# A change to a kernel

A Trainium2 kernel in raw Bass. Each change is traced through the code before it is run; then its result is given, and at the end why.

## The inputs

From the reference program:

~~~python
D_MODEL = 1024
BATCH = 1
SEQ = 256
DEPTH = 1
CTX_LEN = 256
GRID_W = 64
A_HEADS = 4
A_DK = 128
A_DV = 128
A_KW = A_HEADS * A_DK
A_VW = A_HEADS * A_DV
A_CHUNK = 64
B_GROUPS = 4
B_GW = 128
B_W = B_GROUPS * B_GW
B_CHUNK = 2 * GRID_W
D_FF = -(-8 * D_MODEL // (3 * 256)) * 256
N_MOD = 6
EPS = 1e-6
CTX_STATE_COLS = 2 * A_KW + A_VW
SPLIT_IDX = (A_KW, 2 * A_KW, 2 * A_KW + A_VW, 3 * A_KW + A_VW, 3 * A_KW + 2 * A_VW,
             3 * A_KW + 2 * A_VW + B_W, 3 * A_KW + 2 * A_VW + 2 * B_W,
             3 * A_KW + 2 * A_VW + 2 * B_W + D_MODEL)
IN_COLS = 3 * A_KW + 2 * A_VW + 2 * B_W + 2 * D_MODEL
DEPTH_2 = 2
N_MIXERS = 2
N_SB_LAYERS = (DEPTH_2 + 1) // 2
N_MLA_LAYERS = DEPTH_2 // 2
Q_BLOCK = 128
SB_HEADS = 16
SB_HEAD_DIM = D_MODEL // SB_HEADS
MLA_HEADS = 16
MLA_Q_LORA = 256
MLA_KV_LORA = 128
MLA_NOPE_DIM = 64
MLA_ROPE_DIM = 32
MLA_V_DIM = 64
ROPE_THETA = 10000.0
D_FF_2 = 2816
FFN_RESIDUAL_WEIGHT = 0.5
N_NORMS_PER_LAYER = 6
def setup_inputs(seed=0):
    out = dict(first_inputs(seed))
    for name, value in second_inputs(seed + 1).items():
        if name != "x":
            out[name + "_2"] = value
    return out
def setup_inputs(seed=0):
    import zlib
    import numpy as np
    out = dict(_drawn_inputs(seed))
    spreads = {}
    factors = {'ctx': 4.762,
     'c_ctx': 6.229,
     'b_mod': 3.159,
     'g_norm_a': 2.827,
     'ln_v_g': 5.714,
     'ln_v_b': 36.357,
     'b_s': 3.184,
     'mla_q_norm_2': 3.235}
    for name, (base, spread) in spreads.items():
        noise = np.random.default_rng([zlib.crc32(name.encode()), seed]).standard_normal(out[name].shape)
        drawn = base * np.exp(spread * noise) if base else spread * noise
        out[name] = __import__('jax').numpy.asarray(drawn.astype(out[name].dtype))
    for name, factor in factors.items():
        out[name] = (out[name] * factor).astype(out[name].dtype)
    return out
~~~

## The kernel

This version passes the check below. Parts that the changes do not touch are left out, as marked.

~~~python
from contextlib import ExitStack
import concourse.bass as bass
from concourse import mybir
F32 = mybir.dt.float32
F32R = mybir.dt.float32r
I32 = mybir.dt.int32
ALU = mybir.AluOpType
ACT = mybir.ActivationFunctionType
AX = mybir.AxisListType.X
P = 128
T = 256
D = 1024
# ... lines 13 to 15 left out
SLOTS = 10
# ... lines 17 to 22 left out
PARTS = {"fg": 1, "iin": 4, "vin": 4, "up": 4, "sbv": 4, "mla": 4, "mod": 1, "down": 1, "wo": 1, "sbo": 1, "mlao": 1}
C_ID, C_ONE, C_TRI, C_NEG, C_INV, C_SGN, C_SEL, C_END = 0, 128, 256, 384, 512, 513, 514, 516
S_CC, S_BMOD, S_GMIX, S_GFFN, S_GFIN, S_GNA, S_LBG, S_NG2, S_QN, S_KVN, S_END = (
    0, 16, 64, 72, 80, 88, 89, 105, 201, 203, 204)
# ... lines 27 to 37 stand in the diff
    for v in range(7):
        if v == 2:
            plan += [("sbv", i, 1024) for i in range(8)]
            plan += [("sbqk", i, 1024) for i in range(16)]
            plan += [("sbo", i, 1024) for i in range(8)]
        elif v == 5:
            plan += [("mla", i, 2 * MW) for i in range(4)]
            plan += [("mlakv", i, 1024) for i in range(2)]
            plan += [("mlaq", i, 1024) for i in range(4)]
            plan += [("mlao", i, 1024) for i in range(8)]
        else:
            plan += [("up", UP * FFN[v] + i, 1024) for i in range(UP)]
            plan += [("down", FT * FFN[v] + i, 1024) for i in range(FT)]
    return plan
class Values:
    def __init__(self):
        self.value, self.count, self.sems, self.known = {}, {}, {}, False
    def sig(self, kind, *of):
        n = self.count[kind] = self.count.get(kind, 0) + 1
        assert self.value.setdefault((kind, *of), n) == n, (kind, of)
        return (self.sems.get(kind), 1)
    def at(self, kind, *of):
        return (self.sems[kind], self.value[kind, *of]) if self.known else (None, 0)
# ... lines 61 to 64 left out
class Ring:
    def __init__(self, tiles):
        self.tiles, self.place = tiles, {}
        self.restart()
    def restart(self):
        self.i, self.free, self.held = 0, {}, set()
    def take(self, name, free):
        n = len(self.tiles)
        while self.i % n in self.held:
            self.i += 1
        z, self.i = self.i % n, self.i + 1
        before = self.free.get(z)
        self.place[name], self.free[z] = z, free
        return self.tiles[z], before
    def hold(self, name):
        self.held.add(self.place[name])
    def release(self, name):
        self.held.remove(self.place[name])
    def of(self, name):
        return self.tiles[self.place.get(name, 0)]
# ... lines 85 to 90 left out
class Port:
    def __init__(self, eng):
        self.eng, self.met = eng, {}
    def wait_ge(self, sem, value):
        if sem is not None and self.met.get(sem.num, 0) < value:
            self.met[sem.num] = value
            self.eng.wait_ge(sem, value)
def build(nc, a, out):
    plan = weight_plan()
    chunk = {(kind, i): j for j, (kind, i, _) in enumerate(plan)}
    ctx = ExitStack()
    with ctx:
        base = [nc.sbuf_base]
        def at_(name, shape, off, dt=F32):
            return nc.alloc_sbuf_tensor_at(name, shape, dt, offset=off)
        def fixed(name, cols, dt=F32, shape=None):
            off = (base[0] + 31) // 32 * 32
            base[0] = off + cols * 4
            return at_(name, shape or [P, cols], off, dt)
        def sem(name):
            return ctx.enter_context(nc.semaphore(name))
        CST = fixed("CST", C_END)
        SM = fixed("SM", S_END)
        silc_at = (base[0] + 31) // 32 * 32
        SILC = fixed("SILC", 256, shape=[P, 8, 32])
        MOD = fixed("MOD", 96, shape=[P, 48, 2])
        VEC = fixed("VEC", 64)
        LBV = fixed("LBV", 48)
        STA = at_("STA", [P, 16, 8], silc_at)
# ... lines 120 to 124 left out
        base[0] = slot_at + 8192 * SLOTS
        RAW = [at_(f"RAW{i}", [P, 1024], slot_at + 8192 * i) for i in range(SLOTS)]
        WL = [at_(f"WL{i}", [P, 1024], slot_at + 8192 * i, F32R) for i in range(SLOTS)]
        WH = [at_(f"WH{i}", [P, 1024], slot_at + 8192 * i + 4096, F32R) for i in range(SLOTS)]
        tmp_at = (base[0] + 31) // 32 * 32
        base[0] = tmp_at + 11264
        def tmp(name, kb, cols, n, dt=F32, shape=None):
            return Ring([at_(f"{name}{i}", shape or [P, cols], tmp_at + int(kb * 1024) + i * cols * 4, dt)
                         for i in range(n)])
        RB = [at_(f"RB{i}", [P, T], tmp_at + 1024 * i) for i in range(2)]
        TA = tmp("TA", 7, T, 2)
        SS = at_("SS", [P, 12, P], tmp_at)
# ... lines 137 to 141 left out
        def ph(name, kb, shape, dt=F32):
            return at_(name, shape, PB + int(kb * KB), dt)
        BANK = Ring([ctx.enter_context(nc.psum_tensor(f"PS{i}", [P, 512], F32)) for i in range(8)])
        IDN = CST[:, C_ID:C_ID + 128]
        ONE = CST[:, C_ONE:C_ONE + 128]
# ... lines 147 to 153 left out
        EPS4 = VEC[:, 62:63]
        RAW2 = [at_(f"RAW2_{i}", [P, 2048], slot_at + 8192 * i) for i in range(SLOTS)]
        FIRST = tuple(range(KD))
# ... lines 157 to 165 stand in the diff
        WST = ph("WST", 78, [P, 4, P])
        HH = ph("HH", 0, [P, KD, T], F32R)
        HL = ph("HL", 8, [P, KD, T], F32R)
# ... lines 169 to 181 left out
        OF = ph("OF", 92, [P, 4, T])
        OSQ = ph("OSQ", 56, [P, 2, 512])
        GA = ph("GA", 16, [P, 8, T])
# ... lines 185 to 191 stand in the diff
        PF = ph("PF", 20, [P, 4, T])
        DD = ph("DD", 24, [P, 4, T])
        RM = ph("RM", 28, [P, T])
# ... lines 195 to 213 left out
        XN = Ring([ph(f"XN{i}", 64 + 4 * i, [P, 1024]) for i in range(2)])
        TN = Ring([ph(f"TN{i}", 72 + 2 * i, [P, 512]) for i in range(2)])
# ... lines 216 to 223 left out
        QK = Ring([ph(f"QK{i}", 40 + 2 * i, [P, 2, T]) for i in range(2)])
        AB = Ring([ph(f"AB{i}", 60 + 1.5 * i, [P, 384]) for i in range(4)])
        LNB = Ring([ph(f"LNB{i}", 66 + 1.5 * i, [P, 384]) for i in range(4)])
        SPB = Ring([ph(f"SPB{i}", 72 + 1.5 * i, [P, 384]) for i in range(4)])
        AW = Ring([ph(f"AW{i}", 78 + 1.5 * i, [P, 384]) for i in range(4)])
        NU = ph("NU", 57, [P, 2, P], F32R)
        SPH = Ring([ph(f"SPH{i}", 44 + 1.5 * i, [P, 384], F32R) for i in range(4)])
        SPL = Ring([ph(f"SPL{i}", 50 + 1.5 * i, [P, 384], F32R) for i in range(4)])
# ... lines 232 to 234 left out
        POS, ANG, NN, NM = (ph(n, 66 + i, [P, T], I32 if i == 0 else F32)
                            for i, n in enumerate(("POS", "ANG", "NN", "NM")))
# ... lines 237 to 245 left out
        PX = Ring([ph(f"PX{i}", 8 + 2 * i, [P, 512]) for i in range(4)])
# ... lines 247 to 251 left out
        PT = Ring([ph(f"PT{i}", 88 + 2 * i, [P, 512]) for i in range(3)])
        MX = Ring([ph(f"MX{i}", 94 + i / 32, [P, 4]) for i in range(6)])
        RD = Ring([ph(f"RD{i}", 94.25 + i / 32, [P, 4]) for i in range(4)])
        NRM = ph("NRM", 94.5, [P, 2, 8])
        KRT = ph("KRT", 94.75, [P, 2, 64])
        KD_ = at_("KD_", [P, 4, T], x_at + 12288)
        RINGS = (SPH, SPL, TA, MR, MA, BANK, QK, AB, LNB, SPB, AW, PX, PT, MX, RD, SL, GG, Y, XN, TN)
# ... lines 259 to 278 left out
        sig, at = V.sig, V.at
        used = {}
        slot = [(j + 8) % SLOTS for j in range(len(plan))]
        s_raw = [sem(f"s_raw{i}") for i in range(SLOTS)]
# ... lines 283 to 300 left out
        def bank(name, free):
            tile, before = BANK.take(name, free)
            return tile, after(before)
# ... lines 304 to 309 left out
        def pe_program(pe, e):
# ... lines 311 to 314 left out
            def pair(kind, i, name, free, xh, xl, ready):
# ... lines 316 to 326 left out
                used[chunk[kind, 2 * i]] = used[chunk[kind, 2 * i + 1]] = name
            def gate_step(src, k, *tiles):
# ... lines 329 to 332 left out
                for i in tiles:
                    name = ("fg", src, i)
                    if k == 0:
                        b, empty = bank(name, ("fs", src, i))
                        pe.wait_ge(*empty)
                    b = BANK.of(name)
                    for t in range(2):
                        o_ = b[:, t * T:(t + 1) * T]
                        c = slice(i * 256 + t * P, i * 256 + t * P + P)
# ... lines 342 to 348 left out
                if src:
                    used[chunk["fg", k]] = ("fgk", k) if k < KD - 1 else ("fg", 1, 3)
            def values_part(kind, p, done, blocks):
                w, wl, split = weights(kind, p)
                pe.wait_ge(*split)
                for name, free, xh, xl, t in blocks:
                    if p == 0:
                        o_, empty = bank(name, free)
                        pe.wait_ge(*empty)
                    o_ = BANK.of(name)
                    for y in range(2):
                        k, c = 2 * p + y, slice(y * 512, y * 512 + 512)
# ... lines 361 to 366 left out
                used[chunk[kind, p]] = (done, p) if p < 3 else blocks[-1][0]
            def turned_rows(out_, cols, c0, n):
                for z in range(n):
                    m = e.matmul(out_[:, z * P:(z + 1) * P], cols[:, c0 + z:c0 + z + 1].to_broadcast([P, P]), IDN,
                                 start=True, stop=True)
                return m
            def spread(nm):
                b, empty = bank(("rx", nm), ("act", "rb", nm))
# ... lines 375 to 380 left out
            def mods_finish():
                while rows:
                    i = rows.pop(0)
                    b, empty = bank(("modt", i), ("mod", i))
                    pe.wait_ge(*mr_kept(i))
                    pe.wait_ge(*empty)
                    mr = MR.of(("mr", i))
                    if i // 4 in (2, 5):
                        m = e.matmul(b[:, 0:T], CST[:, C_SEL:C_SEL + 1].to_broadcast([P, P]), mr[:, :],
                                     start=True, stop=True)
                    else:
                        for t in range(2):
# ... lines 393 to 399 stand in the diff
                for k in range(KD):
                    p0 = k % 4 * 32
# ... lines 402 to 416 stand in the diff
                pe.wait_ge(*at("ma", i))
# ... lines 418 to 423 stand in the diff
            spread(0)
            mods_finish()
            for k in range(KD):
# ... lines 427 to 433 left out
                mods_finish()
# ... lines 435 to 441 left out
                gate_step(1, k, *range(4))
            pe.wait_ge(*at("hl", 7))
            pe.wait_ge(*at("hcl", 7))
            for p in range(4):
                values_part("iin", p, "iink", [(("vt", z, t), ("vc", z, t), xh, xl, t)
                                               for z, (xh, xl) in enumerate(((HH, HL), (HCH, HCL))) for t in range(2)])
            for c in range(2):
                pair("win", 6 + c, ("pl", "Q", c), ("plc", "Q", c), HH, HL, at("hl", 7))
            def plain(nm, c, i):
                pair("win", i, ("pl", nm, c), ("plc", nm, c), HH, HL, at("hl", 7))
                mods_finish()
            def vb_part(p):
                values_part("vin", p, "vink", [(("vb", t), ("vbc", t), HH, HL, t) for t in range(2)])
            def gla_scores(dr):
                b, empty = bank(("gs", dr), ("gsc", dr))
# ... lines 457 to 466 left out
                for z in range(2):
                    b, empty = bank(("kt", dr, z), ("ktc", dr, z))
# ... lines 469 to 474 left out
            def gla_states(dr):
                b3 = []
                for z in range(3):
                    b, empty = bank(("gst", dr, z), ("ss", dr, 2, 3))
# ... lines 479 to 482 left out
                for h in range(4):
                    for z, n in enumerate([0, 1, 2] if dr == 0 else [3, 2, 1]):
# ... lines 485 to 489 left out
            def gla_out(dr):
                b2 = []
                for z in range(2):
                    b, empty = bank(("go", dr, z), ("o", dr, z))
# ... lines 494 to 498 left out
                for t in range(2):
                    for h in range(4):
                        hs = slice(h * P, (h + 1) * P)
# ... lines 502 to 507 left out
                            st = S0[:, 4 * dr + h, :] if z == 0 else SS[:, 3 * h + z - 1, :]
                            m = e.matmul(b2[t][p0:p0 + 64, hs], QI[:, h, n * 64:n * 64 + 64], st, start=False,
                                         stop=True, skip_group_check=True)
# ... lines 511 to 518 stand in the diff
                pe.wait_ge(*empty)
                for y in range(4):
                    m = e.transpose(b[:, y * P:(y + 1) * P], Pc[:, 2 * z + y // 2, (y % 2) * P:(y % 2 + 1) * P], IDN)
# ... lines 522 to 524 left out
            for dr in range(2):
                b, empty = bank(("s0", dr), ("s0c", dr))
                pe.wait_ge(*at("kcc", 3))
                pe.wait_ge(*at("vc", 1, 1))
                pe.wait_ge(*empty)
                for h in range(4):
                    for t in range(2):
# ... lines 532 to 551 stand in the diff
            gla_out(1)
            plain("GA", 0, 14)
            plain("GA", 1, 15)
            plain("GA", 2, 16)
            for z in range(2):
                b, empty = bank(("ob", z), ("om", z))
# ... lines 558 to 565 left out
            for g in range(4):
                b, empty = bank(("sg", g), ("sgd", g))
# ... lines 568 to 577 left out
            mods_finish()
            for which, (kind, low) in enumerate((("wpa", "al"), ("wpb", "bl"))):
                xh, xl = AH[:, 4 * which:4 * which + 4, :], AL[:, 4 * which:4 * which + 4, :]
                for c in range(2):
                    for t2 in range(2):
                        name = ("mg", which, c, t2)
                        b, empty = bank(name, ("mgd", "a" if which == 0 else "b", c, t2))
                        pe.wait_ge(*at("dve", low))
                        pe.wait_ge(*empty)
                        for t in range(2):
                            for k in range(4):
                                w, wl, split = weights(kind, 2 * c + k // 2)
                                pe.wait_ge(*split)
                                s = slice(k % 2 * 512 + (2 * t2 + t) * P, k % 2 * 512 + (2 * t2 + t) * P + P)
# ... lines 592 to 594 left out
                    used[chunk[kind, 2 * c]] = used[chunk[kind, 2 * c + 1]] = name
            def turn(b, h, z):
                o_, empty = bank(("xt", b, h, z), ("tn", b, h, z) if b else ("tn1", h) if z else ("tn", 0, h, 1))
# ... lines 598 to 603 left out
            def wide(name, kind, i, h, free, lh, ll, first, last):
                w, wl, split = weights(kind, i)
                pe.wait_ge(*split)
                if first:
                    for n in range(2):
                        o_, empty = bank((*name, h, n), free(n))
                        pe.wait_ge(*empty)
                b2 = [BANK.of((*name, h, n)) for n in range(2)]
                for z, (l, r) in enumerate(((lh, w), (lh, wl), (ll, w))):
# ... lines 613 to 928 left out
        def act_program(ac, e):
            cursor = [0]
            def split(last):
                while cursor[0] <= min(last, len(plan) - 1):
# ... lines 933 to 937 left out
                    ac.wait_ge(s_raw[s], 16 * (j // SLOTS + 1))
                    e.activation(WH[s][:, 0:c], RAW[s][:, 0:c], ACT.Copy).then_inc(*sig("hi", j))
                    cursor[0] += 1
            def split_to(kind, i):
                split(chunk[kind, i if kind == "mod" else 2 * i + 1] + 5)
            def rows_in(n):
                e.dma_start(GROW[n % 2][:, :], a["grow"][n:n + 1, :].to_broadcast([P, D])).then_inc(s_grow[n % 2], 16)
# ... lines 945 to 954 left out
            def halves(k):
                ac.wait_ge(*at("dve", "hn", k))
                e.activation(HH[:, k, :], XF[:, k, :], ACT.Identity, bias=MOD[:, k, 0:1], scale=1.0).then_inc(*sig("hh", k))
            def context_halves(k):
                ac.wait_ge(*at("dve", "hcn", k))
                e.activation(HCH[:, k, :], XC[:, k, :], ACT.Identity, bias=MOD[:, k, 1:2],
                             scale=1.0).then_inc(*sig("hch", k))
            def mod_rows(i):
                mr, before = MR.take(("mr", i), ("modt", i))
                ac.wait_ge(*at("modp", i))
                ac.wait_ge(*after(before))
                e.activation(mr[:, :], BANK.of(("modp", i))[:, 0:T], ACT.Copy).then_inc(*sig("act", "mr", i))
# ... lines 967 to 969 left out
            c2 = SM[:, S_CC:S_CC + 16].rearrange("p (k c) -> p k c", c=2)
# ... lines 971 to 976 left out
            mod_rows(0)
            rows_kept(0)
            for k in range(KD):
                if k:
                    mod_rows(k)
# ... lines 982 to 993 left out
            for src, dst in enumerate((FX, FC)):
# ... lines 995 to 1000 left out
            for src, dst in enumerate((VTX, VTC)):
                for t in range(2):
                    ac.wait_ge(*at("vt", src, t))
                    e.activation(dst[:, t, :], BANK.of(("vt", src, t))[:, :], ACT.Copy).then_inc(*sig("vc", src, t))
# ... lines 1005 to 1011 stand in the diff
                for r in ready:
                    ac.wait_ge(*r)
                e.activation(dst[:, 2 * c:2 * c + 2, :], two(BANK.of(("pl", nm, c))[:, :]),
                             ACT.Copy).then_inc(*sig("plc", nm, c))
                split_to("win", i)
# ... lines 1017 to 1066 left out
            for z in range(4):
                ac.wait_ge(*at("kc", z))
                e.activation(Kc[:, 2 * z:2 * z + 2, :], two(BANK.of(("kc", z))[:, :]),
# ... lines 1070 to 1089 stand in the diff
            gla_scores(1)
            rows_in(1)
            split_to("mod", 19)
# ... lines 1093 to 1123 left out
            split_to("wpa", 0)
# ... lines 1125 to 1237 left out
            def gated(v, j):
                _, z, come = gated_of(v, j)
                ac.wait_ge(s_back[z], come)
# ... lines 1241 to 1296 left out
            for pr in range(10):
                if 1 <= pr <= 8:
# ... lines 1299 to 1308 left out
                    for h in hs:
# ... lines 1310 to 1312 left out
                        e.activation(ln[:, :], AB.of(("ab", h))[:, :], ACT.Ln, bias=ONE[:, 0:1]).then_inc(*sig("ln", h))
# ... lines 1314 to 1332 left out
            e.dma_start(POS[:, :], a["pos"].to_broadcast([P, T])).then_inc(s_pos, 16)
# ... lines 1334 to 1446 left out
        def dve_program(dv, e):
            cursor = [0]
            def split(last):
                while cursor[0] <= min(last, len(plan) - 1):
                    j = cursor[0]
                    if plan[j][0] == "mod":
                        cursor[0] += 1
                        continue
                    s, c = slot[j], plan[j][2]
# ... lines 1456 to 1459 left out
            def split_to(kind, i):
                split(chunk[kind, i if kind == "mod" else 2 * i + 1] + 5)
# ... lines 1462 to 1465 left out
            def mod_added(i):
                dv.wait_ge(*at("modt", i))
                b = BANK.of(("modt", i))
                if i // 4 in (2, 5):
                    n, c = i // 4 // 3, slice(i % 4 * T, i % 4 * T + T)
                    dv.wait_ge(s_grow[n], 16)
                    e.tensor_tensor(GROW[n][:, c], b[:, 0:T], GROW[n][:, c], ALU.add).then_inc(*sig("mod", i))
                else:
                    c0, step = (i, KD) if i in FIRST else (2 * i, 1)
                    e.tensor_tensor(MOD[:, c0:c0 + step + 1:step, :], two(b[:, 0:4]),
                                    SM[:, S_BMOD + c0:S_BMOD + c0 + step + 1:step].unsqueeze(2).to_broadcast([P, 2, 2]),
                                    ALU.add).then_inc(*sig("mod", i))
# ... lines 1478 to 1494 stand in the diff
                dv.wait_ge(*after(before))
                for c in came:
                    dv.wait_ge(*c)
                for k in range(KD):
                    c = slice(k * T, (k + 1) * T)
                    w, o_ = (src[:, :, c], out_[:, :, :]) if wide_ else (src[:, c], out_[:, :])
                    if k == 0:
                        e.tensor_scalar(o_, w, s(k), None, ALU.mult).then_inc(*sig("dve", "ma", i, k))
                        continue
                    dv.wait_ge(*at("dve", "ma", i, k - 1))
                    m = e.scalar_tensor_tensor(o_, w, s(k), o_, ALU.mult, ALU.add)
                    m.then_inc(*(sig("dve", "ma", i, k) if k < KD - 1 else sig("ma", i)))
            def summed(i, n):
                g, c0 = i // 4 // 3, i % 4 * T
# ... lines 1509 to 1514 stand in the diff
                                ALU.add).then_inc(*sig("dve", name, dst, "+"))
                dv.wait_ge(*at("dve", name, dst, "+"))
                e.tensor_tensor(VEC[:, dst:dst + n], VEC[:, dst:dst + n], SM[:, gcol:gcol + n],
                                ALU.mult).then_inc(*sig("dve", name, dst))
            def scaled_x(k):
                mod_added(k)
                dv.wait_ge(*at("mod", k))
                g = SM[:, S_GMIX + k:S_GMIX + k + 1].to_broadcast([P, 2])
                e.scalar_tensor_tensor(VAC[:, k, :], MOD[:, KD + k, :], 1.0, g, ALU.add,
# ... lines 1524 to 1534 left out
            def low(k):
                dv.wait_ge(*at("hh", k))
                e.scalar_tensor_tensor(HL[:, k, :], XF[:, k, :], MOD[:, k, 0:1], HH[:, k, :].bitcast(F32), ALU.add,
                                       ALU.subtract).then_inc(*sig("hl", k))
            def context_low(k):
                dv.wait_ge(*at("hch", k))
                e.scalar_tensor_tensor(HCL[:, k, :], XC[:, k, :], MOD[:, k, 1:2], HCH[:, k, :].bitcast(F32), ALU.add,
# ... lines 1542 to 1547 left out
            g0, g1 = SM[:, S_LBG:S_LBG + 8], SM[:, S_LBG + 8:S_LBG + 16]
# ... lines 1549 to 1553 left out
            e.tensor_tensor(L(0), L(1), L(2), ALU.add).then_inc(*sig("dve", "lb", 2))
# ... lines 1555 to 1559 left out
            e.tensor_scalar(L(5), L(4), -1.0, 1.0, ALU.mult, ALU.add).then_inc(*sig("dve", "lb", 5))
# ... lines 1561 to 1581 left out
            for src, dst in enumerate((FX, FC)):
                for c in range(4):
                    dv.wait_ge(*at("fs", src, c))
                    for t in range(2):
                        i = 2 * c + t
                        e.tensor_scalar(dst[:, i, :], dst[:, i, :], OMLB(i), LB(i), ALU.mult,
                                        ALU.add).then_inc(*sig("fm", src, i))
                split(14 + src)
            split(chunk["iin", 3] + 5)
            for i in EARLY:
                sums(i, MA, ME[i], lambda k: SILC[:, k, 0:1], (s_mod[i // 2], 48), at("act", "silc"))
                dv.wait_ge(*at("ma", i))
            e.tensor_copy(VEC[:, 0:KD], SILC[:, :, 0]).then_inc(*sig("dve", "silc"))
            dv.wait_ge(*at("act", "ln c"))
            for i in range(8):
                e.tensor_tensor_scan(Pc[:, i, :], ONE[:, 0:1].to_broadcast([P, T]), Lc[:, i, :], 0.0, ALU.mult,
                                     ALU.add).then_inc(*sig("dve", "pcs", i))
            split_to("win", 6)
            for i in range(4):
                dv.wait_ge(*at("dve", "pcs", i))
                e.tensor_scalar(Pc[:, i, :], Pc[:, i, :], -1.0, Pc[:, i, T - 1:T], ALU.mult,
                                ALU.add).then_inc(*sig("dve", "pcr", i))
            dv.wait_ge(*at("dve", "pcs", 7))
            e.tensor_tensor(Pc[:, 4:8, :], Pc[:, 4:8, :], Lc[:, 4:8, :], ALU.subtract).then_inc(*sig("dve", "pcr", 4))
# ... lines 1606 to 1609 left out
            def plain(i):
                mods_finish()
                split_to("win", i)
# ... lines 1613 to 1618 left out
            def gla_sums(dr):
                F = FX[:, 4 * dr:4 * dr + 4, :]
                dv.wait_ge(*at("lg", dr))
                e.tensor_scalar(F, F, -1.0, 1.0, ALU.mult, ALU.add).then_inc(*sig("dve", "k1", dr))
# ... lines 1623 to 1625 left out
                for h in range(4):
                    e.tensor_tensor_scan(PF[:, h, :], RM[:, :], LG[:, h, :], 0.0, ALU.mult,
                                         ALU.add).then_inc(*sig("pf", dr, h))
# ... lines 1629 to 1658 left out
            def gla_states(dr):
# ... lines 1660 to 1665 left out
                for z, n in enumerate([0, 1, 2] if dr == 0 else [3, 2, 1]):
                    for h in range(4):
# ... lines 1668 to 1671 left out
                        e.scalar_tensor_tensor(SS[:, 3 * h + z, :], prev, AV[:, 4 * h + n:4 * h + n + 1], b[:, c:c + P],
                                               ALU.mult, ALU.add).then_inc(*sig("ss", dr, z, h))
            def gla_out(dr):
                dv.wait_ge(*at("go", dr))
                for t in range(2):
                    b = BANK.of(("go", dr, t))
                    if dr == 0:
                        e.tensor_copy(O[:, t, :], b[:, :]).then_inc(*sig("o", 0, t))
                    else:
                        dv.wait_ge(*at("o", 0, t))
# ... lines 1682 to 1712 stand in the diff
            gla_out(1)
            eight = lambda v: v[:, :, :].rearrange("p a (b c) -> p (a b) c", c=P)
            dv.wait_ge(*at("act", "gv"))
# ... lines 1716 to 1721 left out
            e.tensor_reduce(ST[:, 40:48], eight(OSQ), AX, ALU.add).then_inc(*sig("dve", "on"))
# ... lines 1723 to 1726 left out
            for t in range(2):
# ... lines 1728 to 1732 left out
                e.tensor_tensor(GV[:, t, :], GV[:, t, :], ROW[:, 1, :], ALU.add).then_inc(*sig("dve", "lnv", t, 2))
# ... lines 1734 to 1743 left out
            for z in range(2):
                dv.wait_ge(*at("ob", z))
                e.scalar_tensor_tensor(OF[:, 2 * z:2 * z + 2, :], two(BANK.of(("ob", z))[:, :]), SM[:, S_GNA:S_GNA + 1],
# ... lines 1747 to 1752 left out
            for g in range(4):
# ... lines 1754 to 1756 left out
                e.tensor_tensor(two(ta[:, :]), two(BANK.of(("sg", g))[:, 0:T]),
                                ROW[:, 2, g * P:(g + 1) * P].unsqueeze(1).to_broadcast([P, 2, P]),
                                ALU.add).then_inc(*sig("sgd", g))
# ... lines 1760 to 1769 left out
            mods_finish()
# ... lines 1771 to 1776 left out
            def merged(c, t2):
# ... lines 1778 to 1783 left out
                e.tensor_tensor(MG[:, mt:mt + 2, :], MG[:, mt:mt + 2, :], GB[:, mt:mt + 2, :],
                                ALU.add).then_inc(*sig("mgd", "s", c, t2))
# ... lines 1786 to 1803 left out
            def updates(b, h):
                (banks, end), (grow, come) = block_end(b, h), rows_of(b)
                dv.wait_ge(*end)
                dv.wait_ge(*come)
                if b < 2:
                    dv.wait_ge(*at("mod", 23 if b else 10))
# ... lines 1810 to 1816 left out
            def added(b, h):
                if b < 2:
                    dv.wait_ge(s_x, 16)
                    for n in (1, 0):
                        x = X[:, h, n * 512:(n + 1) * 512]
                        dv.wait_ge(*at("y", b, h, n))
                        e.tensor_tensor(x, x, Y.of(("y", b, h, n))[:, :], ALU.add).then_inc(*sig("xa", b, h, n))
            def sum_of(b, h):
                sta = STA[:, 2 * b + h, :]
                if b >= 2:
                    dv.wait_ge(*at("sq", b, h, 1))
                    e.tensor_tensor(sta[:, 2:3], sta[:, 0:1], sta[:, 1:2], ALU.add).then_inc(*sig("rr", b, h, "sum"))
# ... lines 1829 to 1981 left out
            def gated(v, j):
                _, z, come = gated_of(v, j)
                dv.wait_ge(s_back[z], come)
# ... lines 1985 to 2010 left out
            def angles():
# ... lines 2012 to 2016 left out
                e.tensor_scalar(NN[:, :], ANG[:, :], 0.15915494309189535, 12582912.0, ALU.mult,
                                ALU.add).then_inc(*sig("dve", "ang", 2))
                dv.wait_ge(*at("dve", "ang", 2))
                e.tensor_scalar(NM[:, :], NN[:, :], 12582912.0, None, ALU.subtract).then_inc(*sig("dve", "ang", 3))
                for z, c in enumerate((6.28125, 0.0019340515136718750, 1.2556659146e-06)):
                    dv.wait_ge(*at("dve", "ang", 3 + z))
                    e.scalar_tensor_tensor(ANG[:, :], NM[:, :], -c, ANG[:, :], ALU.mult,
                                           ALU.add).then_inc(*sig("dve", "ang", 4 + z))
# ... lines 2025 to 2043 left out
            e.tensor_scalar(NU[:, 1, :], ONE, -1.0, None, ALU.mult).then_inc(*sig("dve", "nu"))
# ... lines 2045 to 2051 left out
            for pr in range(10):
                if 1 <= pr <= 8:
                    for h in (2 * pr - 2, 2 * pr - 1):
# ... lines 2055 to 2057 left out
                        e.scalar_tensor_tensor(sp[:, :], BANK.of(("sbs", h))[:, 0:384], 0.0, LNB.of(("ln", h))[:, :],
                                               ALU.max, ALU.add).then_inc(*sig("sp_", h))
# ... lines 2060 to 2081 left out
            def latents(h):
# ... lines 2083 to 2094 left out
                e.tensor_tensor(four(CN[:, h, 384:512]), KRT[:, h, 0:32].unsqueeze(1).to_broadcast([P, 4, 32]),
                                KRT[:, h, 32:64].unsqueeze(1).to_broadcast([P, 4, 32]),
                                ALU.add).then_inc(*sig("cn", h, 3))
            def latents_gained(h):
# ... lines 2099 to 2101 left out
                e.tensor_tensor(cg[:, 0:384].rearrange("p (a b) -> p a b", a=3),
                                BANK.of(("ct", h))[:, 0:384].rearrange("p (a b) -> p a b", a=3),
                                bc(SM[:, S_QN:S_QN + 3], P), ALU.mult).then_inc(*sig("cg", h))
# ... lines 2105 to 2190 left out
        def pool_program(po, e):
# ... lines 2192 to 2194 left out
            for dr in range(2):
                s = 1 if dr == 0 else -1
                po.wait_ge(*at("gsc", dr))
                for z, p0 in enumerate((0, 64)):
                    causal(SC[p0:p0 + 64, :, :].rearrange("p h (a b) -> p (h a) b", a=2), s, [[0, 8], [s, 64]],
                           ALU.is_ge).then_inc(*sig("gm", dr, z))
            for pr in range(1, 9):
                for h in (2 * pr - 2, 2 * pr - 1):
                    po.wait_ge(*at("sp_", h))
                    for z, o in enumerate((0, 256)):
                        causal(SPB.of(("sp_", h))[:, o:o + P], 1, [[1, P]], ALU.is_gt).then_inc(*sig("spm", h, z))
                for h in (2 * pr - 2, 2 * pr - 1):
                    po.wait_ge(*at("aw", h))
                    for z, o in enumerate((0, 256)):
                        causal(AW.of(("aw", h))[:, o:o + P], 1, [[1, P]], ALU.is_gt).then_inc(*sig("awm", h, z))
        def sp_program(sp, e):
            e.dma_start(SM[:, :], a["small"]).then_inc(s_const, 16)
            e.dma_start(CST[:, :], a["cst"]).then_inc(s_const, 16)
            def modulation(*chunks):
                for i in chunks:
                    e.dma_start(MC[i][:, :], a["mod"][i]).then_inc(s_mod[i], 16)
            def weights(j):
                kind, i, cols = plan[j]
                if j >= SLOTS:
                    sp.wait_ge(*at(*used[j - SLOTS]))
                elif j >= 2:
                    sp.wait_ge(*at("modp", FIRST[j - 2]))
                n = PARTS.get(kind, 2)
                src = a[kind][i // n - (4 if kind == "win" else 0)][:, i % n * cols:(i % n + 1) * cols]
                dst = RAW2[slot[j]] if kind == "mod" else RAW[slot[j]]
                e.dma_start(dst[:, 0:cols], src).then_inc(s_raw[slot[j]], 16)
# ... lines 2226 to 2240 left out
            def gated_back(v, j):
                n, z, come = gated_of(v, j)
                sp.wait_ge(s_laid[z], come)
# ... lines 2244 to 2247 left out
            def early(i, *free):
                for f in free:
                    sp.wait_ge(*f)
                for z in range(2):
                    e.dma_start(ME[i][:, z, :], a["mod"][i + z]).then_inc(s_mod[i // 2], 16)
            def late(n):
                if n:
                    sp.wait_ge(*at("ma", LATE[n - 1]))
                e.dma_start(MLT[:, :], a["mod"][LATE[n]]).then_inc(s_mod[0], 16)
            for j in range(KD, len(plan)):
                weights(j)
                if j == 9:
# ... lines 2260 to 2265 stand in the diff
                    p = i % UP if kind == "up" else UP + i % FT
                    v = tuple(FFN)[f]
                    if v == 0 and 18 <= p < UP + 6 and p % 8 == 2:
                        late((p - 18) // 8)
# ... lines 2270 to 2383 left out
~~~

## The check

Each version is built for the chip and then run in the instruction-level simulator with its race detector on. The run must end, and the outputs must be finite and agree with the reference within bounds. A version can fail by a data race, a semaphore race, a deadlock, NaN or inf, wrong values, a read of memory that it has not written, or a refusal by the build. The simulator fills memory that was never written with NaN and refuses most reads of bytes that still belong to an earlier tile.

## Change 1, to the kernel above

~~~diff
--- before.py
+++ after.py
@@ -27,11 +27,9 @@
 def weight_plan():
     plan = [("fg", k, 1024) for k in range(KD)] + [("iin", i, 1024) for i in range(4)]
     plan += [("win", i, 1024) for i in range(12, 16)] + [("vin", i, 1024) for i in range(4)]
-    nxt = 12
+    late = {10: (14,), 11: (15, 16), 12: (17,), 13: (18, 19)}
     for i in range(10, 22):
-        n = 2 if i < 14 else 0
-        plan += [("mod", nxt + z, 2048) for z in range(n)]
-        nxt += n
+        plan += [("mod", n, 2048) for n in late.get(i, ())]
         plan += [("win", 2 * i + z, 1024) for z in range(2)]
     plan += [("wpa", i, 1024) for i in range(4)] + [("wpb", i, 1024) for i in range(4)]
     plan += [("wo", i, 1024) for i in range(8)]
@@ -157,9 +155,10 @@
         MC = {i: at_(f"MC{i}", [P, 2048], slot_at + 8192 * z) for z, i in enumerate(FIRST)}
         XC = ph("XC", 80, [P, KD, T])
         MR = Ring([at_(f"MR{i}", [P, T], tmp_at + 9216 + 1024 * i) for i in range(2)])
-        EARLY = (8, 10)
+        EARLY = (8, 10, 12)
         ME = {8: ph("ME0", 64, [P, 2, 2048]), 10: ph("ME1", 80, [P, 2, 2048])}
-        MA = Ring([ph(f"MA{i}", 60 + 2 * i, [P, 2, T]) for i in range(2)])
+        ME[12] = ME[8]
+        MA = Ring([ph(f"MA{i}", kb, [P, 2, T]) for i, kb in enumerate((60, 62, 80))])
         LATE = (20, 21, 22, 23)
         MLT = ph("MLT", 88, [P, 2048])
         ROW = ph("ROW", 72, [P, 3, 512])
@@ -185,7 +184,7 @@
         GB = ph("GB", 24, [P, 8, T])
         OG = ph("OG", 40, [P, 4, T])
         UU = ph("UU", 44, [P, 4, T])
-        Lc = ph("Lc", 64, [P, 8, T])
+        Lc = at_("Lc", [P, 8, T], tmp_at)
         Pc = ph("Pc", 88, [P, 8, T])
         Kc = ph("Kc", 80, [P, 8, T])
         LG = ph("LG", 16, [P, 4, T])
@@ -393,7 +392,7 @@
                             m = e.matmul(b[:, 2 * t:2 * t + 2], mr[:, t * P:(t + 1) * P],
                                          CST[:, C_SEL:C_SEL + 2], start=True, stop=True)
                     m.then_inc(*sig("modt", i))
-            def mod_chunk(i, w, come):
+            def mod_chunk(i, w, come, finish=True):
                 b, empty = bank(("modp", i), ("act", "mr", i) if i in FIRST else ("mr", i))
                 pe.wait_ge(*come)
                 pe.wait_ge(*empty)
@@ -402,15 +401,15 @@
                     m = e.matmul(b[p0:p0 + 32, 0:T], SILC[:, k, :], w[:, k * T:(k + 1) * T], start=(k < 4),
                                  stop=(k >= 4), skip_group_check=True)
                 m.then_inc(*sig("modp", i))
-                mods_finish()
+                if finish:
+                    mods_finish()
                 rows.append(i)
             def mod_first(i):
                 mod_chunk(i, MC[i], (s_mod[i], 16))
-            def mods(*chunks):
-                for i in chunks:
-                    j = chunk["mod", i]
-                    mod_chunk(i, RAW2[slot[j]], (s_raw[slot[j]], 16 * (j // SLOTS + 1)))
-                    used[j] = ("modp", i)
+            def mods(i, finish=True):
+                j = chunk["mod", i]
+                mod_chunk(i, RAW2[slot[j]], (s_raw[slot[j]], 16 * (j // SLOTS + 1)), finish)
+                used[j] = ("modp", i)
             def summed_rows(i, ring, n):
                 b, empty = bank(("modt", i), ("mod", i))
                 ma = ring.of(("ma", i))
@@ -418,6 +417,16 @@
                 pe.wait_ge(*empty)
                 e.matmul(b[:, 0:n], ONE, ma[:, :, :] if n > T else ma[:, :], start=True,
                          stop=True).then_inc(*sig("modt", i))
+            def summed_columns(i):
+                b, empty = bank(("modt", i), ("mod", i))
+                ma = MA.of(("ma", i))
+                pe.wait_ge(*at("ma", i))
+                pe.wait_ge(*empty)
+                for z in range(2):
+                    for t in range(2):
+                        c = 2 * (2 * z + t)
+                        m = e.matmul(b[:, c:c + 2], ma[:, z, t * P:(t + 1) * P], ONE[:, 0:2], start=True, stop=True)
+                m.then_inc(*sig("modt", i))
             pe.wait_ge(*CONST)
             pe.wait_ge(*at("act", "silc"))
             mod_first(0)
@@ -511,8 +520,9 @@
                 m.then_inc(*sig("go", dr))
             vb_part(0)
             vb_part(1)
-            for i in EARLY:
+            for i in EARLY[:2]:
                 summed_rows(i, MA, 2 * T)
+            summed_columns(EARLY[2])
             for z in range(4):
                 b, empty = bank(("kc", z), ("kcc", z))
                 pe.wait_ge(*at("cx", z // 2))
@@ -532,20 +542,18 @@
                         m = e.matmul(b[:, h * P:(h + 1) * P], Kc[:, 4 * dr + h, t * P:(t + 1) * P],
                                      VTC[:, t, h * P:(h + 1) * P], start=(t == 0), stop=(t == 1))
                 m.then_inc(*sig("s0", dr))
-            mods(12)
             plain("OG", 0, 10)
-            mods(13)
+            mods(14)
             gla_scores(0)
-            mods(14)
+            mods(15, False)
             gla_states(0)
-            mods(15)
+            mods(16)
             plain("OG", 1, 11)
             gla_out(0)
-            mods(16)
             plain("UU", 0, 12)
             mods(17)
             gla_scores(1)
-            mods(18)
+            mods(18, False)
             gla_states(1)
             mods(19)
             plain("UU", 1, 13)
@@ -1005,7 +1013,6 @@
             e.preload_act_table_set("natural_log_exp_and_others")
             ac.wait_ge(*at("fm", 1, 7))
             ac.wait_ge(*at("hcl", 7))
-            ac.wait_ge(*at("ma", 8))
             e.activation(Lc[:, :, :], FC[:, :, :], ACT.Ln).then_inc(*sig("act", "ln c"))
             def plain(dst, nm, c, i, *ready):
                 ac.wait_ge(*at("pl", nm, c))
@@ -1070,20 +1077,19 @@
                              ACT.Copy, scale=-1.0).then_inc(*sig("kcc", z))
             gla_logs(0)
             vb_kept()
+            ac.wait_ge(*at("ma", 12))
             for i in range(3):
                 e.dma_start(ROW[:, i, :], a["rows"][i:i + 1, :].to_broadcast([P, 512])).then_inc(s_row, 16)
             e.dma_start(WST[:, :, :], a["wst"]).then_inc(s_row, 16)
             gla_exps(0)
-            split_to("mod", 12)
+            split_to("mod", 14)
             gla_decays(0)
-            split_to("mod", 13)
             plain(OG, "OG", 0, 10, at("cx", 1))
             gla_scores(0)
-            split_to("mod", 15)
+            split_to("mod", 16)
             gla_logs(1)
             plain(OG, "OG", 1, 11)
             gla_exps(1)
-            split_to("mod", 16)
             gla_decays(1)
             split_to("mod", 17)
             plain(UU, "UU", 0, 12)
@@ -1478,17 +1484,17 @@
             def mods_finish():
                 while rows:
                     mod_added(rows.pop(0))
-            def mod_rows(i):
-                mods_finish()
+            def mod_rows(i, finish):
+                if finish:
+                    mods_finish()
                 mr, before = MR.take(("mr", i), ("modt", i))
                 dv.wait_ge(*at("modp", i))
                 dv.wait_ge(*after(before))
                 e.tensor_copy(mr[:, :], BANK.of(("modp", i))[:, 0:T]).then_inc(*sig("mr", i))
                 rows.append(i)
-            def mods(*chunks):
-                for i in chunks:
-                    mod_rows(i)
-                    split_to("mod", i)
+            def mods(i, finish=True):
+                mod_rows(i, finish)
+                split_to("mod", i)
             def sums(i, ring, src, s, *came):
                 ma, before = ring.take(("ma", i), ("modt", i))
                 wide_, out_ = src.shape[1] == 2, ma
@@ -1509,6 +1515,12 @@
                 dv.wait_ge(*at("modt", i))
                 dv.wait_ge(s_grow[g], 16)
                 e.tensor_tensor(GROW[g][:, c0:c0 + n], BANK.of(("modt", i))[:, 0:n], GROW[g][:, c0:c0 + n],
+                                ALU.add).then_inc(*sig("mod", i))
+            def summed_columns(i):
+                dv.wait_ge(*at("modt", i))
+                c = slice(2 * i, 2 * i + 4)
+                e.tensor_tensor(MOD[:, c, :], BANK.of(("modt", i))[:, 0:8].rearrange("p (a b) -> p a b", b=2),
+                                SM[:, S_BMOD + c.start:S_BMOD + c.stop].unsqueeze(2).to_broadcast([P, 4, 2]),
                                 ALU.add).then_inc(*sig("mod", i))
             def scale_of(name, dst, gcol, mcol, which, n):
                 e.tensor_scalar(VEC[:, dst:dst + n], MOD[:, mcol:mcol + n, which], 1.0, None,
@@ -1682,31 +1694,30 @@
                         e.tensor_tensor(O[:, t, :], O[:, t, :], b[:, :], ALU.add).then_inc(*sig("o", 1, t))
             split(chunk["vin", 1] + 5)
             gla_sums(0)
-            for i in EARLY:
+            for i in EARLY[:2]:
                 summed(i, 2 * T)
+            summed_columns(EARLY[2])
             for dr in range(2):
                 dv.wait_ge(*at("s0", dr))
                 e.tensor_copy(S0[:, 4 * dr:4 * dr + 4, :], four(BANK.of(("s0", dr))[:, :])).then_inc(*sig("s0c", dr))
             split(chunk["vin", 3] + 5)
             gla_inputs(0)
-            mods(12)
             gla_decays(0)
             plain(10)
-            mods(13)
+            mods(14)
             gla_scores(0)
-            mods(14)
+            mods(15, False)
             gla_states(0)
-            mods(15)
+            mods(16)
             gla_sums(1)
             plain(11)
             gla_out(0)
             gla_inputs(1)
-            mods(16)
             gla_decays(1)
             plain(12)
             mods(17)
             gla_scores(1)
-            mods(18)
+            mods(18, False)
             gla_states(1)
             mods(19)
             plain(13)
@@ -2260,6 +2271,8 @@
                     early(8)
                 if j == 14:
                     early(10, at("hcl", 7))
+                if j == 18:
+                    early(12, at("ma", 8))
                 kind, i, _ = plan[j]
                 if kind in ("up", "down"):
                     f = i // (UP if kind == "up" else FT)
~~~

### Trace

1. The hunks in order:
   - `weight_plan`: mods 12 and 13 leave the plan. Mod 14 precedes win 20, mods 15 and 16 precede win 22, and so on.
   - Buffers: `EARLY` gains 12, `ME[12] = ME[8]`, and `MA` becomes three tiles at 60, 62 and 80 KB. `Lc` moves to `tmp_at` (8 KB).
   - PE: `mod_chunk` and `mods` take `finish`. New `summed_columns` takes one more PSUM bank, `("modt", 12)`, freed by `("mod", 12)`.
   - PE order: `summed_columns(EARLY[2])` comes before the `kc` loop, and the mods are rearranged.
   - ACT: the wait on `ma 8` before `Lc` goes, a wait on `ma 12` before the `ROW`/`WST` DMAs comes, and the `split_to` calls change.
   - DVE: `finish` flags, `summed_columns` writing `MOD` columns 24 to 27, rearranged mods.
   - SP: `early(12, at("ma", 8))` at j == 18.

2. Plan indices. fg is 0..7, iin 8..11, win 12..15 is 12..15, vin 16..19. Mod 14 is 20, win 20 and 21 are 21 and 22, mods 15 and 16 are 23 and 24, win 22 and 23 are 25 and 26, mod 17 is 27, win 24 and 25 are 28 and 29, mods 18 and 19 are 30 and 31.
   - Can the loads starve? ACT `split_to("mod", 14)` reaches 25, whose load waits `used[15]`, the pair Q 1, which PE issues early.
   - `split_to("mod", 16)` reaches 29 and waits `used[19]`, the vin parts. `split_to("mod", 17)` reaches 32, which needs `used[22]`, the OG 0 pair. Each producer lies earlier on PE.

3. Is ME[12] loaded safely? It reuses 64..80 KB.
   - SP waits `ma 8`, the last read of ME[8]. Its semaphore is `s_mod[6]`: 16 from the first load, then 2 × 16, so 48, which equals the wait.
   - `ROW` (72..78) and `WST` (78..80) overlap it, and `ac.wait_ge(*at("ma", 12))` stands before those DMAs.
   - SP stops at j == 18 for `ma 8`. DVE reaches that after `split(chunk["iin", 3] + 5)`, which is 16, and weights up to 18 are already issued. No cycle there.

4. MA's third tile is 80..82 KB, inside ME[10] (80..96). DVE waits `ma 10` before `sums(12)`, so its reads of ME[10] are done.
   - `Kc` (80..88) then overlaps MA. ACT writes `Kc` after `at("kc", z)`, and PE issues those transposes after the `summed_columns` matmuls. The Trainium skill's TensorE page says matmuls complete in program order, so that order holds.

5. `Lc` at `tmp_at` covers 0..8 KB of the temporary area. RB is 0..2 KB, TA0 is 7..8 KB, SS is 0..6 KB.
   - SS is written by DVE after its own reads of `Lc` in `pcs` and `pcr 4`.
   - `at("hcl", 7)` precedes the ACT write. The earlier users of RB and TA are in omitted lines, so nothing is claimed about them.

6. Does `summed_columns` compute the right columns? `ma[:, z, t*128..]` is 128 columns by 128 partitions as the stationary operand, and `ONE[:, 0:2]` is the moving one.
   - The sum over partitions lands twice in c = 0, 2, 4, 6. DVE reads eight values as (4, 2) into `MOD[:, 24:28, :]`. Shapes agree. Both MOD copies get column 0's value from SILC's first column, `SILC[:, k, 0:1]`. Readers of column 1 for these rows are not seen.

7. `finish=False`: DVE holds rows [14, 15] before `mods(16)`. The MR ring has two tiles, 14 and 15.
   - `mods(16)` on DVE first runs `mods_finish`, waiting modt 14 and 15. PE issues modp 16, then modt 14 and 15, needing only mr 14 and 15, which DVE has copied. No cycle. 18 and 17 behave the same way.

8. Now the PSUM ring at the new bank. `BANK` has eight tiles, and `take` walks `self.i % n`, returning the previous user's free signal. `bank` turns it into the wait `empty`. Count from `vb_part(0)`, calling its first bank b0:
   - `vb_part(0)` takes ("vb", 0) = b0, freed by ("vbc", 0), and ("vb", 1) = b1, freed by ("vbc", 1). `vb_part(1)` has p = 1 and takes nothing.
   - `summed_rows(8)` = b2 and `summed_rows(10)` = b3.
   - `summed_columns(12)` = b4, which is new.
   - `kc` z = 0, 1, 2 = b5, b6, b7.
   - `kc` z = 3 = b8 mod 8 = b0.
   - Before the change the kc banks were b4..b7, exactly filling the eight. Now kc 3 meets b0, whose free signal is ("vbc", 0), so PE waits for vbc 0 before the kc 3 transposes.

9. Question: can vbc 0 arrive before kc 3? By its name and place, it comes from `vb_kept()` on ACT.
   - ACT's printed order is `for z in range(4): ac.wait_ge(*at("kc", z))` with the copies into `Kc`, then `gla_logs(0)`, then `vb_kept()`. ACT therefore waits for kc 3 before it can empty a vb bank.
   - PE waits for vbc 0 before it produces kc 3. Each waits for the other.
   - The position of `vb_part(2)` and `vb_part(3)` in the omitted lines does not rescue this: wherever they lie, the vbc signal sits behind kc 3 on ACT.

10. Could the ring skip b0? `take` skips only tiles in `held`. The printed parts of `vb_part`, the two calls and the `EARLY` loop contain no `BANK.hold`. `values_part` has a few omitted lines that could, but the printed `bank(name, free)` call there already supplies the free signal, and iin's use needs no hold.
    - The body of `vb_kept` is omitted too. Only its name and the `("vbc", t)` free name tie it to the signal.
    - Could the vb copy stand on DVE instead? In the printed DVE order around `summed_columns` there is no such copy.

11. Would DVE unblock PE some other way? DVE runs `summed` for 8 and 10, `summed_columns(12)`, then waits `at("s0", 0)`. PE's s0 comes after kc 3, because it waits `at("kcc", 3)`. So DVE stops there as well. SP stalls later, once weights wait on a `used` value that PE never reaches.

12. Weighing: the data hazards around ME[12], MA, Kc and ROW are closed by printed waits. The eight-bank ring is not: 2 + 3 + 4 = 9 takes span the open vb accumulation, and the ninth needs a release that ACT issues only after the ninth's result. This holds on every schedule, since the queues are fixed. The forecast is a hang, PE on vbc 0 and ACT on kc 3. The residual doubt is a hold in an omitted line.

Verdict before the run: it deadlocks (chance of passing: 8 in 100).

### Result

The version deadlocked.

~~~text
DeadlockException: Deadlock detected!
simulate(): machine quiescent with 64 timeline(s) still parked — deadlock:
  core 0 I-1038: parked on SemWait { wait: SyncWait { sync_type: semaphore, id: 184, ant_name: Some("s_vbc"), wait_mode: sem_ge_imm, wait_value: Some(1), wait_reg: None }, receive_overhead_ns: 29 }
  core 0 I-1057: parked on DeviceAcqu
~~~

## Trying a fix

Steps 8 to 11 of the trace found this fault. The message's `s_vbc` at wait value 1 is step 8's wait for ("vbc", 0) before `kc` 3, and ACT reaches that release only after `kc` 3. The second parked line is cut at `DeviceAcqu`. The repair takes the `("modt", 12)` bank before the vb banks and frees it before `gla_sums(0)`.

~~~diff
--- before.py
+++ after.py
@@ -519,9 +519,9 @@
                                          stop=True, skip_group_check=True)
                 m.then_inc(*sig("go", dr))
+            summed_columns(EARLY[2])
             vb_part(0)
             vb_part(1)
             for i in EARLY[:2]:
                 summed_rows(i, MA, 2 * T)
-            summed_columns(EARLY[2])
             for z in range(4):
                 b, empty = bank(("kc", z), ("kcc", z))
@@ -1693,9 +1693,9 @@
                         dv.wait_ge(*at("o", 0, t))
                         e.tensor_tensor(O[:, t, :], O[:, t, :], b[:, :], ALU.add).then_inc(*sig("o", 1, t))
+            summed_columns(EARLY[2])
             split(chunk["vin", 1] + 5)
             gla_sums(0)
             for i in EARLY[:2]:
                 summed(i, 2 * T)
-            summed_columns(EARLY[2])
             for dr in range(2):
                 dv.wait_ge(*at("s0", dr))
~~~

The ninth take, `kc` 3, now meets the `("modt", 12)` bank. DVE frees it before `gla_sums(0)`, whose wait for `lg` 0 likely stands behind `kc` 3. The `ma` 12 matmuls still precede every write of `Kc`, and `s0` again takes the two vb banks. The total of takes is unchanged. The risks are a wait in a left-out line ahead of the moved calls and a hazard of `Lc` at its new place that the hang hid. Chance of passing: 77 in 100.

The patched version passed the check.

The run confirms that the deadlock is gone and that the moved calls start no new one; the patched version was not run on a chip. The patch cures the fault and keeps every part of the change. It gives up an overlap: PE now waits for `ma` 12 before `vb_part(0)`. Neither move was tested alone. That `lg` 0 and the vb release stand behind `kc` 3 rests on left-out bodies.

## Why change 1 failed

The deciding rule comes from the code: `BANK` has eight tiles, and a reused tile waits for the free signal of its previous user. Before the change the takes from the first vb bank to the last `kc` bank were exactly eight, which protected these lines.

A chip would hang as well (not run): these are waits in the program itself, and the Trainium skill's page on hangs lists unsatisfiable semaphore waits as a cause.

The trace in hindsight. The forecast before the first run was right, with the right cause. Step 8 decided it, and step 9 closed the cycle through ACT's order.

Step 11 is false where it says DVE "runs `summed` for 8 and 10, `summed_columns(12)`, then waits `at("s0", 0)`": `gla_sums(0)` stands before them and waits `at("lg", dr)`, which likely comes from `gla_logs(0)` behind `kc` 3, so DVE likely stops there.

The recounted plan indices, the 48 on `s_mod[6]` and the bank numbers hold. Step 10 rested on left-out lines for a hold and for `vb_kept`; the wait on `s_vbc` rules out such a hold and fits `vb_kept`, whose body stays unseen. The temporary-area users left open in step 5 raised nothing in the patched version, which passed.

To carry over. When a change adds a take from a round-robin PSUM ring, count the takes from each open bank to the point where its freeing engine can act, and check whether that engine first waits, directly or through another engine, for the taker that reuses this bank or for work behind that taker.
